# A change to a kernel

A Trainium2 kernel in Tile for eight cores. Each change is traced through the code before it is run; then its result is given, and at the end why.

## The inputs

From the reference program:

~~~python
D_MODEL = 1024
BATCH = 1
SEQ = 256
DEPTH = 2
CHUNK = 64
N_A_LAYERS = DEPTH // 2
N_B_LAYERS = DEPTH - N_A_LAYERS
A_HEADS = 8
A_HEAD_DIM = D_MODEL // A_HEADS
B_HEADS = 16
B_HEAD_DIM = D_MODEL // B_HEADS
LEFT_CHUNKS = 8
BAND = (LEFT_CHUNKS + 1) * CHUNK
REL_MIN = -(CHUNK - 1)
REL_MAX = 256
N_REL = REL_MAX - REL_MIN + 1
ATTN_SCALE = B_HEAD_DIM ** -0.5
N_GROUPS = 4
EXPERTS_PER_GROUP = 8
N_EXPERTS = N_GROUPS * EXPERTS_PER_GROUP
TOP_K = 2
D_EXPERT = 512
MOE_BLOCK = 256
D_PLE = 256
EPS = 1e-6
NEG_INF = -1e30
kernel_name = "yoco_hgrn2_chunkattn_hiermoe"
_drawn_inputs = setup_float32
def setup_float32(seed: int = 0) -> dict:
    key = jax.random.key(0)
    ks = jax.random.split(key, 24)
    f32 = jnp.float32
    D, F, E, G = D_MODEL, D_EXPERT, N_EXPERTS, N_GROUPS
    def nrm(k, shape, scale):
        return jax.random.normal(k, shape, f32) * scale
    def gain(k, shape):
        return 1.0 + 0.05 * jax.random.normal(k, shape, f32)
    return {
        "x": nrm(ks[0], (BATCH, SEQ, D), 1.0),
        "p": nrm(ks[1], (DEPTH, BATCH, SEQ, D_PLE), 1.0),
        "a_w_in": nrm(ks[2], (N_A_LAYERS, D, 4 * D), D ** -0.5),
        "a_lb_logits": nrm(ks[3], (N_A_LAYERS + 1, D), 0.1),
        "a_out_norm": gain(ks[4], (N_A_LAYERS, D)),
        "a_w_o": nrm(ks[5], (N_A_LAYERS, D, D), D ** -0.5),
        "kv_norm": gain(ks[6], (D,)),
        "w_kv": nrm(ks[7], (D, 2 * D), D ** -0.5),
        "b_w_q": nrm(ks[8], (N_B_LAYERS, D, D), D ** -0.5),
        "b_rel_bias": nrm(ks[9], (N_B_LAYERS, B_HEADS, N_REL), 0.5),
        "b_w_o": nrm(ks[10], (N_B_LAYERS, D, D), D ** -0.5),
        "norm_mix": gain(ks[11], (DEPTH, D)),
        "norm_ffn": gain(ks[12], (DEPTH, D)),
        "norm_ple": gain(ks[13], (DEPTH, D)),
        "moe_w_group": nrm(ks[14], (DEPTH, D, G), D ** -0.5),
        "moe_b_group": nrm(ks[15], (DEPTH, G), 0.01),
        "moe_w_expert": nrm(ks[16], (DEPTH, D, E), D ** -0.5),
        "moe_b_expert": nrm(ks[17], (DEPTH, E), 0.01),
        "moe_w_gate": nrm(ks[18], (DEPTH, E, D, F), D ** -0.5),
        "moe_w_up": nrm(ks[19], (DEPTH, E, D, F), D ** -0.5),
        "moe_w_down": nrm(ks[20], (DEPTH, E, F, D), F ** -0.5),
        "ple_w_proj": nrm(ks[21], (DEPTH, D_PLE, D), D_PLE ** -0.5),
        "ple_w_gate": nrm(ks[22], (DEPTH, D, D), D ** -0.5),
        "final_norm": gain(ks[23], (D,)),
    }
def setup_float32(seed=0):
    import zlib
    import numpy as np
    out = dict(_drawn_inputs(seed))
    spreads = {}
    factors = {'kv_norm': 3.638, 'norm_ple': 3.227, 'moe_b_group': 8.0, 'moe_b_expert': 5.076}
    for name, (base, spread) in spreads.items():
        noise = np.random.default_rng([zlib.crc32(name.encode()), seed]).standard_normal(out[name].shape)
        drawn = base * np.exp(spread * noise) if base else spread * noise
        out[name] = __import__('jax').numpy.asarray(drawn.astype(out[name].dtype))
    for name, factor in factors.items():
        out[name] = (out[name] * factor).astype(out[name].dtype)
    return out
def setup_inputs():
    return {k: jnp.asarray(v).astype(jnp.bfloat16) for k, v in setup_float32(0).items()}
~~~

## The kernel

This version passes the check below. Parts that the changes do not touch are left out, as marked.

~~~python
from contextlib import ExitStack
import concourse.bass as bass
from concourse import mybir
AX8 = ("core_a", "core_b", "hbm")
BF = mybir.dt.bfloat16
HF = mybir.dt.float16
FR = mybir.dt.float32r
F32 = mybir.dt.float32
ALU = mybir.AluOpType
AF = mybir.ActivationFunctionType
X = mybir.AxisListType.X
GROUPS = [list(range(8))]
EPS = 1e-6
D = 1024
WBUFS = 25
WARM = (9, 0, 9, 11, 4, 9, 12, 3, (2, 1))
SHARE = {
    "snd": "xs", "snda": "xs", "wrg1": "wrg0", "wre1": "wre0", "rcv": "xn0", "fix": "xs", "snd10": "winf", "snd11": "winq", "rcv10": "winv", "rcv11": "wino", "oQall": "hT0", "wpp": "junk", "p1r": "gc", "p1T": "l2",
    "wq1": "winf", "wk1": "winq", "wv1": "winv", "wg0": "wino", "wob": "woa",
    "p0": "sig", "p0T": "lnf", "pp0": "k0", "x2Q": "eg", "jQa": "sgu256", "jQb": "l2", "pp1Q": "gc", "xfQ": "x2Qh",
    "eQ": "lnf", "ep0": "so", "x3Q": "rso", "x2T": "xT", "x3T": "xTa", "xTb": "xT", "bias": "S", "sc": "eb", "wn": "hid",
    "x2b": "ki", "x2QT": "sq0", "xmy": "oT0", "tp0": "v0", "oT1": "ki", "kT": "qd", "qT": "t1", "vv": "at", "oQ": "kt",
    "oall": "xb",
}
HELD = 5
FLIGHT = 3300.0
def input_shard_spec():
    return {
        "a_lb_logits": (None, AX8),
        "a_out_norm": (None, AX8),
        "a_w_o": (None, AX8, None),
        "b_w_q": (None, None, AX8),
        "b_w_o": (None, None, AX8),
        "b_rel_bias": (None, AX8, None),
        "ple_w_proj": (None, None, AX8),
        "moe_w_gate": (None, AX8, None, None),
        "moe_w_up": (None, AX8, None, None),
        "moe_w_down": (None, AX8, None, None),
    }
class K:
    def __init__(self, tc, ins, outs, es):
        self.tc, self.nc, self.ins, self.out = tc, tc.nc, ins, outs[0]
        self.cp = es.enter_context(tc.sbuf_pool(name="cp", bufs=1))
        self.wk = es.enter_context(tc.sbuf_pool(name="wk", bufs=1))
        self.wp = es.enter_context(tc.sbuf_pool(name="wp", bufs=WBUFS))
        self.ps = es.enter_context(tc.psum_pool(name="ps", bufs=7))
        self.psw = es.enter_context(tc.psum_pool(name="psw", bufs=1))
        self.bulk = []
        self.cost = []
        self.n = 0
        self.n_x = 0
        self.tab = None
        self.wps = None
    def uid(self, s):
        self.n += 1
        return f"{s}_{self.n}"
    def c(self, shape, dt, name):
        return self.cp.tile(shape, dt, name=name, tag=SHARE.get(name, name))
    def p1(self, shape, dt=F32):
        return self.ps.tile(shape, dt, name=self.uid("p1"), tag="p1")
    def w(self, shape, dt, tag):
        return self.wk.tile(shape, dt, name=self.uid(tag), tag=SHARE.get(tag, tag))
    def load(self, out, in_):
        tc = self.tc
        d = self.nc.sync.dma_start(out=out, in_=in_)
        if self.bulk:
            tc.add_manual_dep(d.ins, self.bulk[-1].ins.name, mybir.DependencyInfo(mybir.DependencyClass.NoSync, mybir.DependencyReason.DATA), reason="order")
        n = 1
        for q in out.shape:
            n *= q
        run = out.shape[-1] * 2
        cost = max(n * 2 / 330.0 * (2 if run < 512 else 1), 60.0)
        fly = cost
        for k in range(len(self.bulk) - 1, -1, -1):
            fly += self.cost[k]
            if (fly > FLIGHT and len(self.bulk) - k >= 4) or len(self.bulk) - k >= 8:
                tc.add_manual_dep(d.ins, self.bulk[k].ins.name, mybir.DependencyInfo(mybir.DependencyClass.Sync, mybir.DependencyReason.DATA), reason="flight")
                break
        self.cost.append(cost)
        self.bulk.append(d)
        return d
    def warm(self, after, n):
        if n and self.wps is None:
            self.wps = self.psw.tile([128, 512], F32, name="wps", tag="wps")
        for k in range(n):
            m = self.nc.tensor.matmul(self.wps[:], self.identh[:], self.ktz[:].rearrange("p c t -> p (c t)"), start=True, stop=True)
            if k == 0:
                self.order(after, m)
        return m if n else after
    def mm(self, out, lhsT, rhs, start, stop, **kw):
        return self.nc.tensor.matmul(out, lhsT, rhs, start=start, stop=stop, **kw)
    def tr(self, out, in_):
        n = in_.shape[0]
        idn = self.ident if in_.dtype == BF else self.identh
        return self.nc.tensor.transpose(out, in_, idn[0:n, 0:n])
    def act(self, out, in_, func, **kw):
        a = self.nc.scalar.activation(out, in_, func, **kw)
        if self.tab is not None:
            self.order(self.tab, a)
        return a
    def order(self, a, b):
        self.tc.add_manual_dep(b.ins, a.ins.name, mybir.DependencyInfo(mybir.DependencyClass.NoSync, mybir.DependencyReason.DATA), reason="order")
    def table(self, name, after=None):
        t = self.nc.scalar.preload_act_table_set(name)
        if after is not None:
            self.order(after, t)
        self.tab = t
    def sigm(self, out, in_, scale):
        u = self.w([128, in_.shape[-1]], F32, "sgu%d" % in_.shape[-1])
        self.act(u[:], in_, AF.Exp, scale=scale)
        self.act(u[:], u[:], AF.Ln, bias=1.0)
        self.act(out, u[:], AF.Exp, scale=-1.0)
    def rsqrt(self, out, in_, n):
        t = self.w(list(in_.shape), F32, "rsq%d" % in_.shape[-1])
        self.act(t[:], in_, AF.Ln, scale=1.0 / n, bias=self.epst[0 : in_.shape[0], :])
        self.rs_last = self.act(out, t[:], AF.Exp, scale=-0.5)
    def gather_all(self, dst, src, pat):
        with self.tc.collective(replica_groups=GROUPS, shared_outs=[dst], sems=1) as cc:
            (r,) = cc.sems
            inc = cc.remote_dma_broadcast_einops(dst, src, remote_sem=r, repeat=pat)
            cc.wait_inc(r, inc, acquire=[dst])
    def all_to_all(self, dst, src, pat):
        with self.tc.collective(replica_groups=GROUPS, shared_outs=[dst], sems=1) as cc:
            (r,) = cc.sems
            inc = cc.remote_dma_broadcast_einops(dst, src, remote_sem=r, rearrange=pat)
            cc.wait_inc(r, inc, acquire=[dst])
    def setup(self):
        nc, ins = self.nc, self.ins
        g = nc.gpsimd
        self.pid_sp = nc.sync.partition_id()
        self.pid_v = nc.vector.partition_id()
        pid = self.pid_sp
        x = self.xs = self.c([128, 2, D], BF, "xs")
        first = nc.scalar.dma_start(out=x[:, 0, :], in_=ins["x"][0, 0:128, :])
        self.load(x[:, 1, :], ins["x"][0, 128:256, :])
        self.table("natural_log_exp_and_others", first)
        self.first = self.wp.tile([128, 4, 512], BF, name="moe_w_gate0_0", tag="w")
        self.gate_tile(self.first, "moe_w_gate", 0, 0)
        rows = self.c([64, 128], BF, "rows")
        nc.vector.memset(rows[:], 0.0)
        def row8(ap, r0, n):
            self.order(self.tab, nc.scalar.dma_start(out=rows[r0 : r0 + n, :], in_=ap))
        row8(ins["norm_mix"][:, :].rearrange("l (r p) -> (l r) p", p=128), 0, 16)
        row8(ins["a_lb_logits"][:, :], 57, 2)
        row8(ins["a_out_norm"][:, :], 56, 1)
        row8(ins["norm_ffn"][:, :].rearrange("l (r p) -> (l r) p", p=128), 16, 16)
        row8(ins["norm_ple"][:, :].rearrange("l (r p) -> (l r) p", p=128), 32, 16)
        row8(ins["kv_norm"][:].rearrange("(r p) -> r p", p=128), 48, 8)
        self.win = []
        for j, nm in ((1, "f"), (0, "q"), (2, "v"), (3, "o")):
            t = self.c([128, 8, 128], BF, "win" + nm)
            self.load(t[:], ins["a_w_in"][0, :, bass.ds(pid * 128 + j * D, 128)].rearrange("(r p) c -> p r c", p=128))
            self.win.append(t)
        self.xcol = self.c([128, 2, 128], BF, "xcol")
        self.woa = self.c([128, D], BF, "woa")
        self.load(self.woa[:], ins["a_w_o"][0])
        self.wr = []
        c = self.c
        ones = self.ones = c([128, 128], BF, "ones")
        nc.vector.memset(ones[:], 1.0)
        self.mhalf = c([128, 1], F32, "mhalf")
        nc.vector.memset(self.mhalf[:], -0.5)
        self.epst = c([128, 1], F32, "epst")
        nc.vector.memset(self.epst[:], EPS)
        ident = self.ident = c([128, 128], BF, "ident")
        g.affine_select(out=ident[:], in_=ones[:], pattern=[[-1, 128]], compare_op=ALU.is_equal, fill=0.0, base=0, channel_multiplier=1)
        identh = self.identh = c([128, 128], HF, "identh")
        nc.vector.tensor_copy(identh[:], ident[:])
        onesh = self.onesh = c([128, 128], HF, "onesh")
        nc.vector.memset(onesh[:], 1.0)
        jrev = self.jrev = c([128, 128], BF, "jrev")
        g.affine_select(out=jrev[:], in_=ones[:], pattern=[[1, 128]], compare_op=ALU.is_equal, fill=0.0, base=-127, channel_multiplier=1)
        ust = self.ust = c([128, 128], BF, "ust")
        g.affine_select(out=ust[:], in_=ones[:], pattern=[[1, 128]], compare_op=ALU.is_gt, fill=0.0, base=0, channel_multiplier=-1)
        mbd = self.mbd = c([128, 128], BF, "mbd")
        g.affine_select(out=mbd[:], in_=ones[:], pattern=[[1, 128]], compare_op=ALU.is_ge, fill=0.0, base=0, channel_multiplier=-1)
        nc.vector.memset(mbd[0:64, 64:128], 0.0)
        a01 = self.a01 = c([128, 4, 64], F32, "a01")
        nc.vector.memset(a01[:], 1.0)
        nc.vector.memset(a01[:, :, 0:1], 0.0)
        io = self.iota = c([128, 32], F32, "iota")
        g.iota(io[:], pattern=[[1, 32]], base=-1000, channel_multiplier=0, allow_small_or_imprecise_dtypes=True)
        ktz = self.ktz = c([128, 4, 128], HF, "ktz")
        nc.gpsimd.memset(ktz[:], 0.0)
        self.H = []
        for h in range(2):
            self.H.append(c([128, 256], BF, f"h{h}"))
        E = self.E = c([128, 2, 32], HF, "E")
        nc.vector.memset(E[:], 0.0)
        e16 = c([128, 16], F32, "e16")
        nc.vector.tensor_reduce(e16[:], ident[:].rearrange("p (R a) -> p a R", a=16), axis=X, op=ALU.add)
        nc.vector.tensor_copy(E[:, 0, 0:16], e16[:])
        nc.vector.tensor_copy(E[:, 1, 16:32], e16[:])
        par = c([128, 2], F32, "par")
        nc.vector.tensor_reduce(par[:], ident[:].rearrange("p (j h a) -> p h j a", h=2, a=16), axis=mybir.AxisListType.XY, op=ALU.add)
        Eh = self.Eh = c([128, 2, 2, 32], HF, "Eh")
        for h in range(2):
            nc.vector.tensor_scalar(Eh[:, h], E[:], par[:, h : h + 1], None, op0=ALU.mult)
        j4 = self.j4 = c([128, 4, 32], F32, "j4")
        j32 = c([128, 32], F32, "j32")
        nc.vector.tensor_reduce(j32[:], ident[:].rearrange("p (j t) -> p t j", j=4), axis=X, op=ALU.add)
        nc.vector.tensor_scalar(j4[:], j32[:].unsqueeze(1).to_broadcast([128, 4, 32]), 1.0 / D, None, op0=ALU.mult)
        pr = self.p1([128, 64], BF)
        self.tr(pr[:], rows[:])
        vec = self.vec = c([128, 64], F32, "vec")
        nc.vector.tensor_copy(vec[:], pr[:])
        self.gmix = [vec[:, 0:8], vec[:, 8:16]]
        self.gffn = [vec[:, 16:24], vec[:, 24:32]]
        self.gple = [vec[:, 32:40], vec[:, 40:48]]
        self.gkv = vec[:, 48:56]
        self.gown = c([128, 3], F32, "gown")
        for l in range(2):
            nc.vector.tensor_copy(self.gown[:, l : l + 1], vec[:, 16 + 8 * l : 24 + 8 * l][:, bass.ds(self.pid_v, 1)])
        nc.vector.tensor_copy(self.gown[:, 2:3], self.gple[0][:, bass.ds(self.pid_v, 1)])
        self.gq = c([128, 8], F32, "gq")
        nc.vector.tensor_scalar(self.gq[:], vec[:, 8:16], 0.125, None, op0=ALU.mult)
        self.onorm = vec[:, 56:57]
        lb = self.lb = c([128, 4], F32, "lb")
        t = c([128, 2], F32, "lbt")
        nc.vector.tensor_sub(t[:, 0:1], vec[:, 58:59], vec[:, 57:58])
        self.act(t[:, 1:2], t[:, 0:1], AF.Exp)
        self.act(t[:, 1:2], t[:, 1:2], AF.Ln, bias=1.0)
        self.act(lb[:, 0:1], t[:, 1:2], AF.Exp, scale=-1.0)
        nc.vector.tensor_sub(lb[:, 1:2], t[:, 0:1], t[:, 1:2])
        rb = ins["b_rel_bias"][0]
        def win(h, start, np_, nt):
            a = rb[h, 0:1]
            return bass.AP(a.tensor, a.offset + start, [[1, np_], [1, nt]])
        h0, h1 = self.H
        g.dma_start(out=h0[64:128, :], in_=win(0, 0, 64, 256))
        g.dma_start(out=h0[0:64, 64:256], in_=win(0, 0, 64, 192))
        g.dma_start(out=h1[:], in_=win(1, -64, 128, 256))
        for h in self.H:
            nc.vector.memset(h[0:64, 0:64], -1e30)
        self.rows2 = self.c([2, 36], BF, "rows2")
        nc.gpsimd.dma_start(out=self.rows2[:, 0:4], in_=ins["moe_b_group"][:, :])
        nc.gpsimd.dma_start(out=self.rows2[:, 4:36], in_=ins["moe_b_expert"][:, :])
    def fold(self, w, g, n, after):
        f = self.nc.gpsimd.tensor_tensor(w.bitcast(HF), w, g.unsqueeze(2).to_broadcast([128, 8, n]), op=ALU.mult)
        self.tc.add_manual_dep(f.ins, after.ins.name, mybir.DependencyInfo(mybir.DependencyClass.Sync, mybir.DependencyReason.DATA), reason="behind the exchange")
    def gate_tile(self, t, nm, l, k):
        for h in range(2):
            self.load(t[:, 2 * h : 2 * h + 2, :], self.ins[nm][l, 2 * h : 2 * h + 2, 128 * k : 128 * (k + 1), :].rearrange("e p f -> p e f"))
    def moe_loads(self, l):
        ins = self.ins
        g, u, d = [], [], []
        small = () if l else self.router_loads(0)
        for dst, nm in ((g, "moe_w_gate"), (u, "moe_w_up")):
            for k in range(8):
                if l == 0 and nm == "moe_w_gate" and k == 0:
                    t = self.first
                else:
                    t = self.wp.tile([128, 4, 512], BF, name=f"{nm}{l}_{k}", tag="w")
                    self.gate_tile(t, nm, l, k)
                    if l == 0 and nm == "moe_w_gate" and k in (1, 2, 3, 4):
                        next(small, None)
                dst.append(t)
        for hf in range(2):
            for f in range(4):
                t = self.wp.tile([128, 4, 512], BF, name=f"wd{l}_{hf}_{f}", tag="w")
                for h in range(2):
                    self.load(t[:, 2 * h : 2 * h + 2, :], ins["moe_w_down"][l, 2 * h : 2 * h + 2, 128 * f : 128 * (f + 1), 512 * hf : 512 * (hf + 1)].rearrange("e p f -> p e f"))
                d.append(t)
        return g, u, d
    def router_loads(self, l):
        ins = self.ins
        self.wrg = self.c([8, 128, 4], BF, f"wrg{l}")
        self.wre = self.c([8, 128, 32], BF, f"wre{l}")
        self.load(self.wrg[:], ins["moe_w_group"][l].rearrange("(r p) c -> r p c", p=128))
        yield
        self.load(self.wre[:], ins["moe_w_expert"][l].rearrange("(r p) c -> r p c", p=128))
        yield
    def router_turn(self, l, after):
        p = self.p1([128, 36, 8], BF)
        for e in range(36):
            m = self.tr(p[:, e, :], self.wrg[:, :, e] if e < 4 else self.wre[:, :, e - 4])
            self.order(after, m)
        t = self.c([128, 8, 36], BF, f"wr{l}")
        self.nc.vector.tensor_copy(t[:].rearrange("p r c -> p c r"), p[:])
        self.wr.append(t)
        return m
    def mid_loads(self):
        nc, ins, pid = self.nc, self.ins, self.pid_sp
        def pk(t, ap):
            ap = ap.rearrange("(r p) c -> p r c", p=128)
            for h in range(2):
                self.load(t[:, 4 * h : 4 * h + 4, :], ap[:, 4 * h : 4 * h + 4, :])
        self.wg0 = self.c([128, D], BF, "wg0")
        self.load(self.wg0[:], ins["ple_w_gate"][0, bass.ds(pid * 128, 128), :])
        self.p0 = self.c([128, 2, 256], BF, "p0")
        self.load(self.p0[:], ins["p"][0, 0].rearrange("(i p) k -> p i k", p=128))
        small = self.router_loads(1)
        self.wqkv = [self.c([128, 8, 128], BF, nm) for nm in ("wq1", "wk1", "wv1")]
        pk(self.wqkv[0], ins["b_w_q"][0])
        self.wpp = self.c([128, 2, 256], BF, "wpp")
        self.load(self.wpp[:], ins["ple_w_proj"][:, :, :].rearrange("l (p r) c -> p l (r c)", r=2))
        pk(self.wqkv[1], ins["w_kv"][:, bass.ds(pid * 128, 128)])
        next(small)
        self.p1r = self.c([128, 2, 256], BF, "p1r")
        for i in range(2):
            self.load(self.p1r[:, i, :], ins["p"][1, 0].rearrange("(S i a) k -> i S a k", i=2, a=16)[i])
            if i == 0:
                pk(self.wqkv[2], ins["w_kv"][:, bass.ds(pid * 128 + D, 128)])
                next(small)
        self.wob = self.c([128, 8, 128], BF, "wob")
        pk(self.wob, ins["b_w_o"][0])
    def mid_pre0(self, after):
        nc = self.nc
        pt = self.p1([128, 2, 256], BF)
        for i in range(2):
            for k in range(2):
                self.tr(pt[:, k, 128 * i : 128 * (i + 1)], self.p0[:, i, k:256:2])
        p0T = self.c([128, 2, 256], BF, "p0T")
        nc.vector.tensor_copy(p0T[:], pt[:])
        pp = self.p1([128, 256])
        for k in range(2):
            self.mm(pp[:], self.wpp[:, 0, 128 * k : 128 * (k + 1)], p0T[:, k, :], k == 0, k == 1)
        self.pp0 = self.c([128, 256], F32, "pp0")
        self.act(self.pp0[:], pp[:], AF.Copy)
        self.fold(self.wqkv[0][:], self.gq, 128, after)
    def mid_pre1(self, after):
        nc = self.nc
        self.fold(self.wqkv[1][:], self.gkv, 128, after)
        self.fold(self.wqkv[2][:], self.gkv, 128, after)
        self.bias = self.c([128, 2, 3, 128], BF, "bias")
        for h in range(2):
            pb = self.p1([128, 3, 128])
            for blk, j in ((0, 0), (1, 1), (2, 0)):
                m = self.mm(pb[:, blk, :], self.H[h][:, 128 * j : 128 * (j + 1)], self.jrev[:], True, True)
                self.order(after, m)
            if h:
                self.act(self.bias[:, h], pb[:], AF.Copy)
            else:
                self.order(self.paid, nc.vector.tensor_copy(self.bias[:, h], pb[:]))
        pt = self.p1([128, 2, 2, 128], BF)
        for i in range(2):
            for k in range(2):
                self.order(m, self.tr(pt[:, i, k, :], self.p1r[:, i, k:256:2]))
        p1T = self.c([128, 2, 2, 128], BF, "p1T")
        self.order(self.paid, nc.vector.tensor_copy(p1T[:], pt[:]))
        m = self.router_turn(1, m)
        pp = self.p1([128, 2, 128])
        for i in range(2):
            for k in range(2):
                q = self.mm(pp[:, i, :], p1T[:, i, k, :], self.wpp[:, 1, 128 * k : 128 * (k + 1)], k == 0, k == 1)
                self.order(m, q)
# ... lines 347 to 350 left out
    def tail_loads(self):
        ins, nc = self.ins, self.nc
        self.wg1 = []
        for r in range(8):
            if r % 2 == 0:
                t = self.wp.tile([128, 2, D], BF, name=f"wg1_{r // 2}", tag="w")
                self.wg1.append(t)
            if r == HELD:
                yield
            self.load(t[:, r % 2, :], ins["ple_w_gate"][1, 128 * r : 128 * (r + 1), :])
        self.fnQ = self.c([128, 256], BF, "fnQ")
        for j in range(4):
            self.load(self.fnQ[32 * j : 32 * (j + 1), :], ins["final_norm"][256 * j : 256 * (j + 1)].partition_broadcast(32))
    def hgrn(self):
        nc, c = self.nc, self.c
        xs = self.xs
        ss = c([128, 2], F32, "ss0")
        junk = c([128, 2, D], BF, "junk")
        self.act(junk[:, 0, :], xs[:, 0, :], AF.Square, accum_out=ss[:, 0:1])
        nc.vector.scalar_tensor_tensor(junk[:, 1, :], xs[:, 1, :], 1.0, xs[:, 1, :], op0=ALU.mult, op1=ALU.mult, accum_out=ss[:, 1:2])
        rs = c([128, 2], F32, "rs0")
        self.rsqrt(rs[:], ss[:], D)
        xn = c([128, 2, D], HF, "xn0")
        hT = c([128, 8, 256], HF, "hT0")
# ... lines 375 to 384 left out
        def projT(w):
            p = self.p1([128, 256])
            for r in range(8):
                self.mm(p[:], w[:, r, :], hT[:, r, :], r == 0, r == 7)
            return p
# ... lines 390 to 412 left out
        nc.vector.tensor_tensor(z[:], z[:], gcf, op=ALU.add)
        ki = c([128, 256], FR, "ki")
        self.act(ki[:], z[:], AF.Exp, scale=-1.0, bias=self.lb[:, 1:2])
        self.act(v[:], pv[:], AF.Copy)
        qd = c([128, 256], FR, "qd")
        nc.vector.tensor_tensor(qd[:], pq[:], eg[:].rearrange("p c t -> p (c t)"), op=ALU.mult)
        kt = c([128, 256], HF, "kt")
# ... lines 420 to 435 left out
        S = c([128, 3, 128], F32, "S")
        Sb = c([128, 3, 128], FR, "Sb")
        nc.vector.tensor_copy(S[:, 0, :], pP[:, 0, :])
        for ch in (1, 2):
# ... lines 440 to 469 left out
    def share_x(self, xT, name, gain=None, warm=0, beside=None):
# ... lines 471 to 482 left out
        xall = self.wk.tile([128, 8, 258], HF, name="xall" + name, tag="xall" + "ab"[self.n_x % 2])
        self.n_x += 1
        self.gather_all(xall[:], pay[:], "R p f -> S p R f")
        if beside is not None:
            m = beside(m)
        self.warmed = self.warm(m, warm)
        ss = c([128, 2], F32, "ssx" + name)
        nc.vector.tensor_reduce(ss[:], xall[:, :, 256:258].bitcast(BF).rearrange("p r i -> p i r"), axis=X, op=ALU.add)
        rs = c([128, 2], F32, "rsx" + name)
        self.rsqrt(rs[:], ss[:], D)
        return xall, rs
    def spread(self, rs, warm=0):
        v = self.nc.vector
        dg = self.w([128, 2, 128], HF, "dg")
        for i in range(2):
            v.tensor_scalar(dg[:, i, :], self.identh[:], rs[:, i : i + 1], None, op0=ALU.mult)
        p = self.p1([128, 256])
        m = self.mm(p[:], self.onesh[:], dg[:].rearrange("p i t -> p (i t)"), True, True)
        self.warm(m, warm)
        return p
    def row_sums(self, snd, w, rhs):
        for u in range(4):
            p = self.p1([128, 2, 256])
            for j in range(2):
                b = 2 * u + j
                m = self.mm(p[:, j, :], w[:, 128 * b : 128 * (b + 1)], rhs, True, True)
            if u % 2:
                self.act(snd[:, 2 * u : 2 * u + 2, 0:256], p[:], AF.Copy)
            else:
                self.nc.vector.tensor_copy(snd[:, 2 * u : 2 * u + 2, 0:256], p[:])
        return m
    def out_proj(self, oT, wo, xT, name, after=None, warm=0):
        nc, c = self.nc, self.c
        oall = self.wk.tile([128, 8, 256], HF, name="oall" + name, tag="xb")
        self.gather_all(oall[:], oT[:], "R p f -> S p R f")
        self.warm(after, warm)
        p = self.p1([128, 256])
        for r in range(8):
            self.mm(p[:], wo[:, r, :], oall[:, r, :], r == 0, r == 7)
        xn = c([128, 256], F32, "xT" + name)
        nc.vector.tensor_tensor(xn[:], p[:], xT[:], op=ALU.add)
        return xn
    def out_proj0(self, oT, wo, xT, name, warm=0):
# ... lines 526 to 528 left out
        rcv = self.wk.tile([128, 8, 256], HF, name="rcv" + name, tag="xb")
# ... lines 530 to 535 left out
        self.rb = [rb[:, 0], rb[:, 1]]
        self.warm(m, warm)
        p = self.p1([128, 256])
        for r in range(8):
# ... lines 540 to 543 left out
    def moe(self, l, xall, rs, wts, warm=0):
# ... lines 545 to 550 left out
        xb = self.wk.tile([128, 2, D], HF, name=f"xb{l}", tag="xb")
        for i in range(2):
# ... lines 553 to 555 left out
            self.act(xb[:, i, :], pt[:].rearrange("p r c -> p (r c)"), AF.Copy, scale=rs[:, i : i + 1])
        self.warm(m, warm)
        Lg = w([128, 2, 4], F32, "Lg")
        Le = w([128, 2, 32], F32, "Le")
# ... lines 560 to 602 left out
        E = mybir.EngineType
# ... lines 604 to 617 left out
        M = w([128, 2, 32], F32, "M")
# ... lines 619 to 630 left out
        eb = w([128, 512], F32, "eb")
        self.table("silu_and_others", last)
        last = self.act(eb[:], pG[:], AF.Silu)
        self.table("natural_log_exp_and_others", last)
        hid = w([128, 512], HF, "hid")
        hT = w([128, 4, 128], HF, "hT")
# ... lines 637 to 660 left out
        Y = w([128, 2, 512], HF, "Y")
# ... lines 662 to 665 left out
        def down(hf, fs):
            nonlocal m
            for f in fs:
                for q in range(2):
                    for e in range(4):
                        t = self.mm(pY[hf][q][32 * e : 32 * e + 32, :], hT[:, f, 32 * e : 32 * e + 32], dw[4 * hf + f][:, e, 256 * q : 256 * q + 256], f == 0, f == 3)
                        if l and m is not None:
                            self.order(m, t)
                        m = t
        def out(hf):
            a = v.tensor_copy(Y[:, hf, 0:256], pY[hf][0][:])
            b = self.act(Y[:, hf, 256:512], pY[hf][1][:], AF.Copy)
            if l and hf:
                self.order(self.behind[0], a)
                self.order(self.behind[1], b)
            return Y[:, hf, :], selT, m
# ... lines 682 to 687 left out
    def overflow(self):
        l, flag, xall, rs, pos, gmy = self.spill
        nc, ins = self.nc, self.ins
        v = nc.vector
        buf = [self.cp.tile([128, 4, 512], BF, name=f"ova{l}", tag="hT0"), self.wk.tile([128, 4, 512], BF, name=f"ovb{l}", tag="xb")]
# ... lines 693 to 696 left out
        hT = self.wk.tile([128, 4, 128], HF, name=f"ovh{l}", tag="rsq256")
        yf = self.wk.tile([128, 2, 512], HF, name=f"ovy{l}", tag="eb")
# ... lines 699 to 702 left out
        with self.tc.If(flag > 0, preferred_fallthrough_block=False):
            v.tensor_copy(perm[:, :, 0:64].rearrange("p i (s a) -> p i s a", s=4), self.identh[:].rearrange("p (s i a) -> p i s a", s=4, i=2))
            v.scalar_tensor_tensor(gov[:], pos[:], -968.0, gmy[:], op0=ALU.is_ge, op1=ALU.mult)
            with self.tc.For_i(0, 4, hint_engines=()) as e:
                for i in range(2):
# ... lines 708 to 736 left out
                    else:
                        lo = slice(64 * i, 64 * i + 64)
                        for j in range(2):
                            for hf in range(2):
                                fx = self.fix[lo, j, 512 * hf : 512 * (hf + 1)]
                                self.mm(pG[lo, :], perm[:, j, 0:64], yf[:, hf, :], True, True)
                                v.tensor_tensor(fx, fx, pG[lo, :], op=ALU.add)
    def combine0(self, halves, xT, warm=0):
        nc, c = self.nc, self.c
        snd = c([128, 8, 256], HF, "snd")
# ... lines 747 to 760 left out
        self.all_to_all(rcv[:], snd[:], "R p S f -> S p R f")
        self.mid_pre0(self.warm(m, warm))
        p = self.p1([128, 256])
        for r in range(8):
# ... lines 765 to 768 left out
    def ple0(self, x2, warm=(0, 0)):
# ... lines 770 to 773 left out
        nc.vector.tensor_tensor(sq[:], x2[:], x2[:], op=ALU.mult)
        snd = self.wk.tile([128, 8, 258], HF, name="sndp0", tag="xalla")
        m = self.row_sums(snd, self.wg0, xg[:])
        pp = self.p1([128, 2])
        for i in range(2):
            self.order(m, self.mm(pp[:, i : i + 1], sq[:, 128 * i : 128 * (i + 1)], self.onesh[:, 0:1], True, True))
        self.paid = nc.vector.tensor_copy(snd[:, :, 256:258].bitcast(BF), pp[:].unsqueeze(1).to_broadcast([128, 8, 2]))
        rcv = self.wk.tile([128, 8, 258], HF, name="rcvp0", tag="xallb")
        self.all_to_all(rcv[:], snd[:], "R p S f -> S p R f")
        self.n_x = 0
        self.warm(self.mid_pre1(m), warm[0])
        ss = c([128, 2], F32, "ssxp0")
        nc.vector.tensor_reduce(ss[:], rcv[:, :, 256:258].bitcast(BF).rearrange("p r i -> p i r"), axis=X, op=ALU.add)
        rs = c([128, 2], F32, "rsxp0")
        self.rsqrt(rs[:], ss[:], D)
        pz = self.p1([128, 256])
        for r in range(8):
            self.mm(pz[:], self.identh[:], rcv[:, r, 0:256], r == 0, r == 7)
        e = c([128, 256], F32, "ep0")
        self.act(e[:], pz[:], AF.Copy)
        self.table("sigmoid_and_others", self.rs_last)
        rb = self.spread(rs, warm[1])
        nc.vector.tensor_tensor(e[:], e[:], rb[:], op=ALU.mult)
        self.act(e[:], e[:], AF.Sigmoid)
        nc.vector.tensor_tensor(e[:], e[:], self.pp0[:], op=ALU.mult)
        x3 = c([128, 256], F32, "x3T")
        nc.vector.tensor_tensor(x3[:], e[:], x2[:], op=ALU.add)
        return x3
    def attn_table(self, m):
        self.table("natural_log_exp_and_others", self.paid_act)
        return m
    def attn(self, xall, rs, warm=0):
        nc, c = self.nc, self.c
        v = nc.vector
        wq, wk, wv = self.wqkv
        raw = []
        for w, nm in ((wk, "kR"), (wq, "qR")):
            p = self.p1([128, 256])
            for r in range(8):
                self.mm(p[:], w[:, r, :].bitcast(HF), xall[:, r, 0:256], r == 0, r == 7)
            t = c([128, 256], F32, nm)
            self.act(t[:], p[:], AF.Copy)
            raw.append(t)
        rb = self.spread(rs)
        qk = []
        for t, nm in zip(raw, ("kT", "qT")):
            u = c([128, 256], HF, nm)
            v.tensor_tensor(u[:], t[:], rb[:], op=ALU.mult)
            qk.append(u)
        kT, qT = qk
        ps = [self.p1([128, 384]) for _ in range(2)]
        for i in range(2):
            for h in range(2):
                sl = slice(64 * h, 64 * h + 64)
                self.mm(ps[h][:, 128 * i : 128 * i + 128 * (i + 1)], qT[sl, 128 * i : 128 * (i + 1)], kT[sl, 0 : 128 * (i + 1)], True, True)
        pv = self.p1([128, 2, 128])
        vv = c([128, 2, 128], HF, "vv")
        for i in range(2):
            for r in range(8):
                m = self.mm(pv[:, i, :], xall[:, r, 128 * i : 128 * (i + 1)], wv[:, r, :].bitcast(HF), r == 0, r == 7)
        self.warm(m, warm)
        for i in range(2):
            self.act(vv[:, i, :], pv[:, i, :], AF.Copy, scale=rs[:, i : i + 1])
        bias = self.bias[:].rearrange("p h b t -> p h (b t)")
        sc = self.w([128, 2, 384], F32, "sc")
        mx = self.w([128, 2, 2], F32, "mx")
        sm = self.w([128, 2, 2], F32, "sm")
        wn = self.w([128, 2, 384], HF, "wn")
        wT = c([128, 2, 3, 128], HF, "wT")
        po = self.p1([128, 256])
        oT = c([128, 256], HF, "oT1")
        for i in range(2):
            cs = slice(128 * i, 128 * i + 128 * (i + 1))
            for h in range(2):
                v.tensor_tensor_reduce(sc[:, h, cs], ps[h][:, cs], bias[:, h, cs], scale=-1.0, scalar=3e38, op0=ALU.add, op1=ALU.min, accum_out=mx[:, i, h : h + 1])
                self.act(sc[:, h, cs], sc[:, h, cs], AF.Exp, scale=-1.0, bias=mx[:, i, h : h + 1], accum_out=sm[:, i, h : h + 1])
            v.reciprocal(sm[:, i, :], sm[:, i, :])
            pw = self.p1([128, 2, i + 1, 128], HF)
            for h in range(2):
                v.tensor_scalar(wn[:, h, cs], sc[:, h, cs], sm[:, i, h : h + 1], None, op0=ALU.mult)
                for sb in range(i + 1):
                    self.tr(pw[:, h, sb, :], wn[:, h, 128 * (i + sb) : 128 * (i + sb + 1)])
            v.tensor_copy(wT[:, :, i : 2 * i + 1, :], pw[:])
            for h in range(2):
                for sb in range(i + 1):
                    self.av = self.mm(po[64 * h : 64 * h + 64, 128 * i : 128 * (i + 1)], vv[:, sb, 64 * h : 64 * h + 64], wT[:, h, i + sb, :], sb == 0, sb == i)
            self.act(oT[:, 128 * i : 128 * (i + 1)], po[:, 128 * i : 128 * (i + 1)], AF.Copy)
        return oT
    def tail(self, halves, xT, warm=0):
        nc, c = self.nc, self.c
        v = nc.vector
        fix = self.fix
        W = (640, 512)
        rcv = [c([128, 2, W[hf]], HF, f"rcv1{hf}") for hf in range(2)]
        snds = [c([128, 2, W[hf]], HF, f"snd1{hf}") for hf in range(2)]
        nc.gpsimd.tensor_copy(snds[0][:, :, 512:640], self.pp1[:])
        with self.tc.collective(replica_groups=GROUPS, shared_outs=[r[:] for r in rcv], sems=2) as cc:
            incs = []
            for hf, (Y, selT, down) in enumerate(halves):
                snd = snds[hf]
                own = fix[:, :, 512 * hf : 512 * (hf + 1)]
                acc = [self.p1([128, 512]) for _ in range(2)]
                m = self.mm(acc[1][:], self.identh[:], own[:, 1, :], True, False)
                self.order(down, m)
                for i in range(2):
                    m = self.mm(acc[i][:], selT[:, i, :], Y, i == 0, True)
                last = self.act(snd[:, 1, 0:512], acc[1][:], AF.Copy)
                self.behind = v.tensor_tensor(snd[:, 0, 0:512], acc[0][:], own[:, 0, :], op=ALU.add), last
                incs.append(cc.remote_dma_broadcast_einops(rcv[hf][:], snd[:], remote_sem=cc.sems[hf], rearrange="R (S a) i f -> S (R a) i f"))
            for hf in range(2):
                cc.wait_inc(cc.sems[hf], incs[hf], acquire=[rcv[hf][:]])
        n = len(self.bulk)
        for _ in self.held:
            pass
        self.tc.add_manual_dep(self.bulk[n].ins, self.behind[0].ins.name, mybir.DependencyInfo(mybir.DependencyClass.Sync, mybir.DependencyReason.DATA), reason="behind the exchange")
        self.table("sigmoid_and_others", last)
        px = self.p1([128, 256])
        pz = self.p1([128, 256])
        xT = c([128, 2, 4, 32], HF, "x2QT")
        j4 = self.j4[:].rearrange("p j t -> p (j t)")
        def then(m, t):
            self.order(m, t)
            return t
        for hf in range(2):
            m = self.warm(m, warm[hf])
            pt = self.p1([128, 4, 32])
            for b in range(4):
                for i in range(2):
                    m = then(m, self.mm(pt[:, b, :], rcv[hf][:, i, 128 * b : 128 * (b + 1)], self.E[:, i, :], i == 0, i == 1))
            for j in (2 * hf, 2 * hf + 1):
                for i in range(2):
                    m = then(m, self.mm(px[32 * j : 32 * j + 32, :], self.E[:, i, :], rcv[hf][:, i, 256 * (j % 2) : 256 * (j % 2) + 256], i == 0, i == 1))
            v.tensor_tensor(
                xT[:].rearrange("p h j t -> p j h t")[:, 2 * hf : 2 * hf + 2], pt[:].rearrange("p (j h) t -> p j h t", h=2),
                self.gple[1].rearrange("p (j h) -> p j h", h=2)[:, 2 * hf : 2 * hf + 2].unsqueeze(3).to_broadcast([128, 2, 2, 32]), op=ALU.mult)
            if hf == 0:
                pp1 = self.p1([128, 256])
                for j in range(4):
                    q = slice(32 * j, 32 * j + 32)
                    for h in range(2):
                        for i in range(2):
                            m = then(m, self.mm(pp1[q, 128 * h : 128 * (h + 1)], self.Eh[q, h, i, :], rcv[0][q, i, 512:640], i == 0, i == 1))
            if hf == 0:
                t = c([128, 256], HF, "pp1Q")
                v.tensor_copy(t[:], pp1[:])
                pp1 = t
            else:
                ss = c([128, 1], F32, "sQa")
                self.act(self.w([128, 256], F32, "jQa")[:], px[:], AF.Square, accum_out=ss[:])
                x2 = c([128, 256], HF, "x2h")
                v.tensor_copy(x2[:], px[:])
            for r in range(4 * hf, 4 * hf + 4):
                if r == 6:
                    p = self.p1([128, 1])
                    m = then(m, self.mm(p[:], j4, ss[:], True, True))
                    t = c([128, 1], F32, "mQ")
                    v.tensor_scalar(t[:], p[:], EPS, None, op0=ALU.add)
                    rs = c([128, 1], F32, "rQa")
                    nc.gpsimd.tensor_tensor(rs[:], t[:], self.mhalf[:], op=ALU.pow)
                for j in range(4):
                    m = then(m, self.mm(pz[32 * j : 32 * j + 32, :], xT[:, r % 2, r // 2, :], self.wg1[r // 2][:, r % 2, 256 * j : 256 * j + 256], r == 0, r == 7))
        e = c([128, 256], HF, "eQ")
        last = self.act(e[:], pz[:], AF.Sigmoid, scale=rs[:])
        self.table("natural_log_exp_and_others", last)
        v.tensor_tensor(e[:], e[:], pp1[:], op=ALU.mult)
        x3 = c([128, 256], HF, "x3Q")
        v.tensor_tensor(x3[:], e[:], x2[:], op=ALU.add)
        ss = c([128, 1], F32, "sQb")
        jk = c([128, 256], BF, "jQb")
        v.scalar_tensor_tensor(jk[:], x3[:], 1.0, x3[:], op0=ALU.mult, op1=ALU.mult, accum_out=ss[:])
        p = self.p1([128, 1])
        self.mm(p[:], j4, ss[:], True, True)
        rf = c([128, 1], F32, "rQb")
        self.rsqrt(rf[:], p[:], 1)
        xf = c([128, 256], HF, "xfQ")
        v.tensor_tensor(xf[:], x3[:], self.fnQ[:], op=ALU.mult)
        oall = c([128, 8, 256], BF, "oQall")
        dst = self.out[0].rearrange("(r t) (j f) -> j t r f", r=8, j=4)
        with self.tc.collective(replica_groups=GROUPS, shared_outs=[oall[:]], sems=4) as cc:
            o = c([128, 256], BF, "oQ")
            v.tensor_scalar(o[:], xf[:], rf[:], None, op0=ALU.mult)
            incs = []
            for h in range(4):
                ps = slice(32 * h, 32 * h + 32)
                incs.append(cc.remote_dma_broadcast_einops(oall[ps], o[ps], remote_sem=cc.sems[h], repeat="R p f -> S p R f"))
            for h in range(4):
                cc.wait_inc(cc.sems[h], incs[h], acquire=[oall[32 * h : 32 * h + 32]])
        for j in range(4):
            eng = (nc.sync, nc.scalar)[j % 2]
            eng.dma_start(out=dst[j], in_=oall[32 * j : 32 * j + 32])
    def run(self):
        nc, c = self.nc, self.c
        self.setup()
        w0 = self.moe_loads(0)
        oT = self.hgrn()
        xT = self.out_proj0(oT, self.woa, self.xT, "a")
        xall, rs = self.share_x(xT, "m0", self.gown[:, 0:1])
        halves = self.moe(0, xall, rs, w0)
        halves = iter(halves)
        first = next(halves)
        self.mid_loads()
        w1 = self.moe_loads(1)
        W = WARM
        x2 = self.combine0(self.again(first, halves), xT, W[0])
        x3 = self.ple0(x2, W[1:3])
        xall, rs = self.share_x(x3, "a1", warm=W[3], beside=self.attn_table)
        oT = self.attn(xall, rs, W[4])
        xT = self.out_proj(oT, self.wob, x3, "b", self.av, W[5])
        xall, rs = self.share_x(xT, "m1", self.gown[:, 1:2], W[6])
        xp = c([128, 2, 128], HF, "xmy")
        nc.vector.tensor_copy(xp[:].rearrange("p i (s a) -> p i s a", s=8), xT[:].rearrange("p (s i a) -> p i s a", s=8, i=2))
        self.fix = c([128, 2, D], HF, "fix")
        nc.gpsimd.memset(self.fix[:], 0.0)
        px = self.p1([128, 2, 128], HF)
        for i in range(2):
            self.tr(px[:, i, :], xp[:, i, :])
        nc.vector.tensor_copy(self.fix[:, :, bass.ds(self.pid_v * 128, 128)], px[:])
        self.held = self.tail_loads()
        next(self.held)
        self.tail(self.moe(1, xall, rs, w1, W[7]), xT, W[8])
    @staticmethod
    def again(first, rest):
        yield first
        yield from rest
def kernel(tc, ins, outs):
    with ExitStack() as es:
        K(tc, ins, outs, es).run()
~~~

## The check

Each version is built for the chip and then run in the instruction-level simulator with its race detector on. The run must end, and the outputs must be finite and agree with the reference within bounds. A version can fail by a data race, a semaphore race, a deadlock, NaN or inf, wrong values, a read of memory that it has not written, or a refusal by the build. The simulator fills memory that was never written with NaN and refuses most reads of bytes that still belong to an earlier tile. Tile gives a tile its slot at its first write; tiles of one tag take their slots in the order in which the code first writes them, while other ready work may be reordered; a deadlock over slots is found when the kernel is built.

## Change 1, to the kernel above

~~~diff
--- before.py
+++ after.py
@@ -196,7 +196,7 @@
         Eh = self.Eh = c([128, 2, 2, 32], HF, "Eh")
         for h in range(2):
             nc.vector.tensor_scalar(Eh[:, h], E[:], par[:, h : h + 1], None, op0=ALU.mult)
-        j4 = self.j4 = c([128, 4, 32], F32, "j4")
+        j4 = self.j4 = c([128, 4, 32], FR, "j4")
         j32 = c([128, 32], F32, "j32")
         nc.vector.tensor_reduce(j32[:], ident[:].rearrange("p (j t) -> p t j", j=4), axis=X, op=ALU.add)
         nc.vector.tensor_scalar(j4[:], j32[:].unsqueeze(1).to_broadcast([128, 4, 32]), 1.0 / D, None, op0=ALU.mult)
@@ -918,7 +918,7 @@
                 v.tensor_copy(t[:], pp1[:])
                 pp1 = t
             else:
-                ss = c([128, 1], F32, "sQa")
+                ss = c([128, 1], FR, "sQa")
                 self.act(self.w([128, 256], F32, "jQa")[:], px[:], AF.Square, accum_out=ss[:])
                 x2 = c([128, 256], HF, "x2h")
                 v.tensor_copy(x2[:], px[:])
@@ -938,7 +938,7 @@
         v.tensor_tensor(e[:], e[:], pp1[:], op=ALU.mult)
         x3 = c([128, 256], HF, "x3Q")
         v.tensor_tensor(x3[:], e[:], x2[:], op=ALU.add)
-        ss = c([128, 1], F32, "sQb")
+        ss = c([128, 1], FR, "sQb")
         jk = c([128, 256], BF, "jQb")
         v.scalar_tensor_tensor(jk[:], x3[:], 1.0, x3[:], op0=ALU.mult, op1=ALU.mult, accum_out=ss[:])
         p = self.p1([128, 1])
~~~

### Trace

1. Diff, in order.
   - Hunk 1: `j4`, [128, 4, 32] in pool `cp`, tag "j4", turns from F32 to FR (float32r). It is still 512 bytes a partition.
   - Hunk 2: the first `ss` in `tail`, [128, 1], tag "sQa", turns to FR. A ScalarE `accum_out` writes it.
   - Hunk 3: the second `ss`, tag "sQb", turns to FR. A VectorE `accum_out` writes it.
   - No semaphore, pool tag, shape or index changes. Both PSUM outputs `p = self.p1([128, 1])` stay F32.

2. Space. `SHARE` names none of "j4", "sQa" and "sQb", neither as key nor as value, and float32r occupies four bytes here as F32 does. Growth is zero, and slot order is unchanged.

3. Do the operand pairs agree in dtype? The printed readers of `self.j4` are in `tail`: `j4 = self.j4[:].rearrange("p j t -> p (j t)")`, then `self.mm(p[:], j4, ss[:], True, True)` at `r == 6`, and the same call after `jQb`. In both, lhsT is [128, 128] FR and rhs is [128, 1] FR. Neither matmul mixes F32 with FR, since all three tiles changed together.

4. Is `j4` fully written before its read? `nc.vector.tensor_scalar(j4[:], j32[:].unsqueeze(1).to_broadcast([128, 4, 32]), 1.0 / D, ...)` covers all 4 × 32 elements. Each is 0 or 1/1024, a power of two, which any shortened mantissa holds exactly. Writing FR from VectorE has precedent in `qd`, and from ScalarE in `ki`, both as ordinary full outputs. This hunk closes on values and coverage.

5. Would rounding spoil the mean square? `ss` holds a sum of 256 squares for a quarter row. `j4` adds partitions equal modulo 32, four of them, and scales by 1/1024. For t = 0 those are partitions 0, 32, 64 and 96. A relative rounding of `ss` passes at about half size through `ALU.pow` with -0.5, or through `rsqrt`. A reduced mantissa shifts one scale per token slightly, beside data already in HF and BF. Wrong values are not supported by this.

6. Ordering. `self.act(self.w([128, 256], F32, "jQa")[:], px[:], AF.Square, accum_out=ss[:])` writes all of `ss`. The matmul reads the same tile object, so the RAW edge remains. The second pair has the same form. No wait went with the edit, no new access appeared, and the `then` chain gains no edge. Race and deadlock find no footing.

7. Are the accumulator outputs legal in FR? The Trainium skill, on DVE scalar operands and state, says the accumulator read rejects int32 at compile time and that an fp32 view passes. It does not name float32r. Both accumulator writes formerly named plain F32, as do `mx` and `sm` in `attn`. The printed code has no FR accumulation target; `e16`, `par` and `j32` are also reduced in F32 and then copied or scaled into their narrower use. A builder check that accepts only full fp32 as an accumulation target would meet these two lines. The question stays open.

8. Is a float32r matmul with one moving column legal? In the first trip that matters, hf = 1 and r = 6, the output is [128, 1] F32, the stationary operand is [128, 128] FR, and the moving operand is [128, 1] FR. Its innermost count is 1, which is odd. As F32 the instruction takes the plain fp32 path; FR selects a different matmul form. The skill's PSUM page treats float32r as special, noting that such matmuls force col_grp=0xf, so the instruction is not a mere relabelling. The other FR tiles that are printed, `ki`, `qd` and `Sb`, are 128 or 256 wide, though their matmuls are left out in `hgrn`. The skill does not say whether a single moving column is allowed, so nothing printed closes this risk. After `jQb`, the second call repeats the shape exactly.

9. Remaining reads. `v.tensor_scalar(t[:], p[:], EPS, None, op0=ALU.add)` and `self.rsqrt(rf[:], p[:], 1)` read the F32 PSUM tile `p`; the pow on GpSimd reads `t` and `mhalf` from SBUF. Neither consumer sees FR, and GpSimd touches no PSUM. NaN has no new source, since sums of squares stay non-negative.

10. Weighing. Space, coverage, ordering and magnitude all close. Two legality questions remain, both met at build: float32r as the target of `accum_out` on two engines, and a float32r matmul with an odd count of one column. Neither has a precedent in the printed code, and no stated rule proves either refused. The likeliest failure is therefore a refusal by the build, with the one-column FR matmul and the FR accumulators as its places. If both are accepted, the version should pass, because the numeric effect is small.

Verdict before the run: the build refuses it (chance of passing: 36 in 100).

### Result

The version was refused by the build.

~~~text
ValueError: Not accumulating in float32! This might be a precision bug. Fix or silence `with nc.allow_low_precision(reason=...):`
~~~

## Trying a fix

Step 7 found this: "Not accumulating in float32!" fits the FR `ss` of hunk 2, named as `accum_out`. The message names neither line, so both are mended. Let the sums accumulate in F32; a copy then supplies the FR operand that pairs with `j4`.

~~~diff
--- before.py
+++ after.py
@@ -919,6 +919,8 @@
                 pp1 = t
             else:
-                ss = c([128, 1], FR, "sQa")
-                self.act(self.w([128, 256], F32, "jQa")[:], px[:], AF.Square, accum_out=ss[:])
+                sa = c([128, 1], F32, "sQa")
+                self.act(self.w([128, 256], F32, "jQa")[:], px[:], AF.Square, accum_out=sa[:])
+                ss = c([128, 1], FR, "sQar")
+                v.tensor_copy(ss[:], sa[:])
                 x2 = c([128, 256], HF, "x2h")
                 v.tensor_copy(x2[:], px[:])
@@ -939,7 +941,9 @@
         x3 = c([128, 256], HF, "x3Q")
         v.tensor_tensor(x3[:], e[:], x2[:], op=ALU.add)
-        ss = c([128, 1], FR, "sQb")
+        sb = c([128, 1], F32, "sQb")
         jk = c([128, 256], BF, "jQb")
-        v.scalar_tensor_tensor(jk[:], x3[:], 1.0, x3[:], op0=ALU.mult, op1=ALU.mult, accum_out=ss[:])
+        v.scalar_tensor_tensor(jk[:], x3[:], 1.0, x3[:], op0=ALU.mult, op1=ALU.mult, accum_out=sb[:])
+        ss = c([128, 1], FR, "sQbr")
+        v.tensor_copy(ss[:], sb[:])
         p = self.p1([128, 1])
         self.mm(p[:], j4, ss[:], True, True)
~~~

Both accumulators become F32 again, and both matmuls still read FR on each side. Two [128, 1] tiles add a few padded bytes, and each copy is ordered by its data. The main risk is a second refusal that the first hid: step 8's FR matmul with a single moving column, an odd count, now reaches the builder. That risk outweighs rounding and space together. Chance of passing: 42 in 100.

The patched version was refused by the build.

~~~text
(Matmult: I-2003)Source Kernel "test_kernel:timed_kernel"File "kernel.py",line 91 [INTERNAL_ERROR] [NCC_IXCG864] ISA check failed - Please open a support ticket at https:/issues/new. You may also be able to obtain more information using the 'XLA_IR_DEBUG' and 'XLA_HLO_DEBUG' environment variables.
~~~

### A second try, on top of the first

The first fault is gone: the accumulator message no longer appears, and the one it hid, step 8's, now shows. "ISA check failed" is raised for instruction I-2003 at line 91, which is the `return` of `mm`. The message names neither the operand nor the rule. The change turned the operands of two printed `mm` calls to FR: the one at `r == 6` and the one after `jQb`. In both, `ss` gives one moving column and `p` one output column, an odd count that passed as F32. The 128-column stationary `j4` is even, so the single column is the likely fault. The repair has to give the FR form an even count: each copy fills two equal columns, `p` gets two, and its readers take the first. Both places need it; `mm` itself stays shared.

~~~diff
--- before.py
+++ after.py
@@ -921,14 +921,14 @@
                 sa = c([128, 1], F32, "sQa")
                 self.act(self.w([128, 256], F32, "jQa")[:], px[:], AF.Square, accum_out=sa[:])
-                ss = c([128, 1], FR, "sQar")
-                v.tensor_copy(ss[:], sa[:])
+                ss = c([128, 2], FR, "sQar")
+                v.tensor_copy(ss[:], sa[:].to_broadcast([128, 2]))
                 x2 = c([128, 256], HF, "x2h")
                 v.tensor_copy(x2[:], px[:])
             for r in range(4 * hf, 4 * hf + 4):
                 if r == 6:
-                    p = self.p1([128, 1])
+                    p = self.p1([128, 2])
                     m = then(m, self.mm(p[:], j4, ss[:], True, True))
                     t = c([128, 1], F32, "mQ")
-                    v.tensor_scalar(t[:], p[:], EPS, None, op0=ALU.add)
+                    v.tensor_scalar(t[:], p[:, 0:1], EPS, None, op0=ALU.add)
                     rs = c([128, 1], F32, "rQa")
                     nc.gpsimd.tensor_tensor(rs[:], t[:], self.mhalf[:], op=ALU.pow)
@@ -944,10 +944,10 @@
         jk = c([128, 256], BF, "jQb")
         v.scalar_tensor_tensor(jk[:], x3[:], 1.0, x3[:], op0=ALU.mult, op1=ALU.mult, accum_out=sb[:])
-        ss = c([128, 1], FR, "sQbr")
-        v.tensor_copy(ss[:], sb[:])
-        p = self.p1([128, 1])
+        ss = c([128, 2], FR, "sQbr")
+        v.tensor_copy(ss[:], sb[:].to_broadcast([128, 2]))
+        p = self.p1([128, 2])
         self.mm(p[:], j4, ss[:], True, True)
         rf = c([128, 1], F32, "rQb")
-        self.rsqrt(rf[:], p[:], 1)
+        self.rsqrt(rf[:], p[:, 0:1], 1)
         xf = c([128, 256], HF, "xfQ")
         v.tensor_tensor(xf[:], x3[:], self.fnQ[:], op=ALU.mult)
~~~

Two moving and two output columns give an even count in both FR matmuls, and the readers still see [128, 1]. Both columns are written, so nothing reads NaN. An [128, 2] F32 output takes 8 bytes of one bank, and the padded SBUF tiles should not grow. The remaining risk is that the unnamed check concerns something other than the column count. Values shift only by the FR rounding. Chance of passing: 85 in 100.

The patched version passed the check.

The check confirms that F32 accumulators with a copy into FR, and two-column operands and outputs, are accepted with values in bounds; the patched version was not run on a chip. It does not separate the moving column count from the output's, nor test either matmul alone. The patch cures both faults for the check, keeps FR in both matmuls, and adds two small VectorE copies and a duplicate column. No other printed place needs mending.

## Why change 1 failed

Two rules decide the case, and both come from the build's messages and the runs. The first is that the `accum_out` of a ScalarE activation must go to float32 unless `nc.allow_low_precision` is given. The elementwise FR write of `j4` accumulates nothing and stays FR in the patched version.

The second showed once the first was cured: a float32r matmul with a [128, 1] moving operand and a [128, 1] output fails the ISA check, and with two columns in each it is accepted. The edit widened both together, so the runs do not say which of the two counts the check reads, and an even-count rule is the reading that they support without stating it.

Before the change, F32 protected both matters: "sQa" and "sQb" were plain F32 sums, and the one-column matmuls took the fp32 form. One column is not refused in itself: `ple0` multiplies by `self.onesh[:, 0:1]`, in float16, in the kernel that passes.

On a chip. The build refuses this version, so no program exists and nothing reaches a chip.

The trace in hindsight. Steps 7 and 8 decided it, and both hold. Step 7 asked whether a check accepts only full fp32 as an accumulation target, and the first refusal answered yes for at least one of the two writes. Step 8 doubted the FR matmul with a single moving column. The next refusal, met once the accumulators were F32, and the pass with two columns bear it out.

Step 10 ranked the two level as a refusal by the build; the accumulators came first and hid the matmul.

To carry over. When a tile is retyped to float32r for a matmul, look up who writes it and how wide the matmul is: keep an `accum_out` target in float32 and copy it into the float32r tile, and expect a one-column float32r matmul to be refused where two columns pass.
